# A change to a kernel

A Trainium2 kernel in raw Bass. Each change is traced through the code before it is run; then its result is given, and at the end why.

## The inputs

From the reference program:

~~~python
D_MODEL = 2048
BATCH = 1
SEQ = 256
DEPTH = 1
HEAD_DIM = 128
N_ATT_HEADS = 8
N_KV_GROUPS = 2
HEADS_PER_GROUP = N_ATT_HEADS // N_KV_GROUPS
ATT_WIDTH = N_ATT_HEADS * HEAD_DIM
KV_WIDTH = N_KV_GROUPS * HEAD_DIM
N_CONV_GROUPS = 8
CONV_WIDTH = N_CONV_GROUPS * HEAD_DIM
MIX_WIDTH = ATT_WIDTH + CONV_WIDTH
N_MIX_GROUPS = N_ATT_HEADS + N_CONV_GROUPS
N_BRANCH = 3
CMP_BLOCK = 32
CMP_STRIDE = 16
CMP_HIDDEN = 512
SLC_BLOCK = 64
N_SELECT = 16
WINDOW = 512
Q_BLOCK = 128
CONV_K = 3
PEER_HEADS = 8
N_KEYS = 128
N_EXPERTS = N_KEYS * N_KEYS
PEER_QDIM = 256
PEER_HALF = PEER_QDIM // 2
PEER_TOPK = 16
TOKEN_CHUNK = 128
ALPHA = (2.0 * DEPTH) ** 0.25
BETA = (8.0 * DEPTH) ** -0.25
LN_EPS = 1e-5
RMS_EPS = 1e-6
NEG_INF = -1e30
FORCE_BONUS = 1e4
SPLIT_SIZES = (ATT_WIDTH, KV_WIDTH, KV_WIDTH, KV_WIDTH, KV_WIDTH, KV_WIDTH, KV_WIDTH,
               N_ATT_HEADS * N_BRANCH, CONV_WIDTH, CONV_WIDTH, CONV_WIDTH)
IN_WIDTH = sum(SPLIT_SIZES)
def setup_inputs(seed: int = 0) -> dict:
    key = jax.random.key(seed)
    ks = jax.random.split(key, 24)
    L, D = DEPTH, D_MODEL
    nrm = lambda k, shape, sc: jax.random.normal(k, shape, jnp.float32) * sc
    col_scale = np.concatenate([
        np.ones(ATT_WIDTH), np.ones(KV_WIDTH), np.full(KV_WIDTH, BETA), np.ones(KV_WIDTH),
        np.full(KV_WIDTH, BETA), np.ones(KV_WIDTH), np.full(KV_WIDTH, BETA),
        np.ones(N_ATT_HEADS * N_BRANCH), np.full(CONV_WIDTH, BETA), np.ones(CONV_WIDTH),
        np.ones(CONV_WIDTH)]).astype(np.float32)
    return {
        'x': nrm(ks[0], (BATCH, SEQ, D), 1.0),
        'w_in': nrm(ks[1], (L, D, IN_WIDTH), D ** -0.5) * jnp.asarray(col_scale),
        'cmp_k_pos': nrm(ks[2], (L, CMP_BLOCK, HEAD_DIM), 0.1),
        'cmp_k_w1': nrm(ks[3], (L, CMP_BLOCK * HEAD_DIM, CMP_HIDDEN), (CMP_BLOCK * HEAD_DIM) ** -0.5),
        'cmp_k_b1': nrm(ks[4], (L, CMP_HIDDEN), 0.01),
        'cmp_k_w2': nrm(ks[5], (L, CMP_HIDDEN, HEAD_DIM), CMP_HIDDEN ** -0.5),
        'cmp_v_pos': nrm(ks[6], (L, CMP_BLOCK, HEAD_DIM), 0.1),
        'cmp_v_w1': nrm(ks[7], (L, CMP_BLOCK * HEAD_DIM, CMP_HIDDEN), (CMP_BLOCK * HEAD_DIM) ** -0.5),
        'cmp_v_b1': nrm(ks[8], (L, CMP_HIDDEN), 0.01),
        'cmp_v_w2': nrm(ks[9], (L, CMP_HIDDEN, HEAD_DIM), CMP_HIDDEN ** -0.5),
        'conv_w': nrm(ks[10], (L, CONV_K, CONV_WIDTH), 0.5),
        'head_norm_g': 1.0 + nrm(ks[11], (L, MIX_WIDTH), 0.02),
        'w_out': nrm(ks[12], (L, MIX_WIDTH, D), BETA * MIX_WIDTH ** -0.5),
        'ln1_g': 1.0 + nrm(ks[13], (L, D), 0.02),
        'ln1_b': nrm(ks[14], (L, D), 0.01),
        'w_query': nrm(ks[15], (L, D, PEER_HEADS * PEER_QDIM), D ** -0.5),
        'sub_keys': nrm(ks[16], (L, PEER_HEADS, 2, N_KEYS, PEER_HALF), PEER_HALF ** -0.5),
        'expert_u': nrm(ks[17], (L, N_EXPERTS, D), D ** -0.5),
        'expert_v': nrm(ks[18], (L, N_EXPERTS, D), BETA),
        'ln2_g': 1.0 + nrm(ks[19], (L, D), 0.02),
        'ln2_b': nrm(ks[20], (L, D), 0.01),
    }
def setup_inputs(seed=0):
    import zlib
    import numpy as np
    out = dict(_drawn_inputs(seed))
    spreads = {}
    factors = {'cmp_k_pos': 3.051, 'cmp_k_b1': 31.207, 'cmp_v_b1': 2.96, 'ln2_g': 8.508, 'ln2_b': 16.746}
    for name, (base, spread) in spreads.items():
        noise = np.random.default_rng([zlib.crc32(name.encode()), seed]).standard_normal(out[name].shape)
        drawn = base * np.exp(spread * noise) if base else spread * noise
        out[name] = __import__('jax').numpy.asarray(drawn.astype(out[name].dtype))
    for name, factor in factors.items():
        out[name] = (out[name] * factor).astype(out[name].dtype)
    return out
~~~

## The kernel

This version passes the check below. Parts that the changes do not touch are left out, as marked.

~~~python
import concourse.bass as bass
from concourse import mybir
F32 = mybir.dt.float32
F32R = mybir.dt.float32r
BF16 = mybir.dt.bfloat16
U32 = mybir.dt.uint32
ALU = mybir.AluOpType
ACT = mybir.ActivationFunctionType
AX = mybir.AxisListType
P = 128
D = 2048
SEQ = 256
KC = D // P
HD = 128
NH, NG = 8, 2
R = NH // NG
ATT_W = NH * HD
CONV_W = 1024
KV0 = ATT_W
GATE0 = KV0 + 6 * 256
U0 = GATE0 + 3 * NH
B0 = U0 + CONV_W
C0 = B0 + CONV_W
NCMP = (SEQ - 32) // 16 + 1
CHID = 512
NKEY = 128
TOPK = 16
NU = 16
RU = 8
RV = 7
AHEAD = 4
EARLY_V = 4
PH = 8
V0_PICKS = TOPK * PH
PE_PICKS = V0_PICKS + TOPK
RD = 6
FD = 40
FA = 24
ROWS = (NKEY - FD) * NKEY
LEAD = 3
G_TOK = 8
NG_T = P // G_TOK
PICKS = (P, P - TOPK)
IDS_AT = {(0, 4): 1, (8, 9): 10, (9, 1): 11, (9, 9): 12, (10, 1): 13, (10, 9): 14, (11, 1): 15}
IDS_AT.update({(n, 1): n + 1 for n in range(1, 9)})
HOT0_AT = {180 + 5 * b // 2: b for b in range(NG_T)}
HOT1_AT = {15 * TOPK + 4 + 4 * b // 3: b for b in range(9)}
HTW = SEQ + 2
TCOL = (slice(0, P), slice(P + 2, SEQ + 2))
JOBS = [(0, (0,)), (1, (0,)), (0, (1,)), (1, (1,))] + [(h, (0, 1)) for h in range(2, PH)]
QBANK = (4, 2)
SBANK = (7, 6)
ALPHA = 2.0 ** 0.25
SCALE = HD ** -0.5
LN_EPS = 1e-5
RMS_EPS = 1e-6
MASKED = 1e30
SLOPES = [2.0 ** (-8.0 * (h + 1) / NH) for h in range(NH)]
RING = 6
TILES = 22
KORD = [[0, 1, 2, 3, 8, 9, 10, 11, 4, 5, 6, 7, 12, 13, 14, 15]] + [list(range(KC))] * 3
def item_table():
    order = [("T", t, c) for t in range(2) for c in range(8)]
    for t in range(2, 10):
        for c in range(8):
            order += [("C", 8 * (t - 2) + c), ("T", t, c)]
    order += [("T", t, c) for t in range(10, TILES) for c in range(8)]
    order += [("O", j, i) for j in range(4) for i in range(KC)]
    return order
ORDER = item_table()
ITEM = {key: n for n, key in enumerate(ORDER)}
N_ITEMS = len(ORDER)
def T(t, c):
    return ITEM["T", t, c]
def C(q):
    return ITEM["C", q]
def O(j, i):
    return ITEM["O", j, i]
def done(t):
    return T(t, 7) + 1
def chunk_end(n):
    return T(n // 2, 4 * (n % 2) + 3) + 1 if n < 2 * TILES else O((n - 2 * TILES) // 4, 4 * (n % 4) + 3) + 1
def chunk_loads(n):
    return n // 4 + (n % 4 >= 2)
def kind_of(t):
    return ("c", "c", "K", "V", "Q", "Q", "C", "U", "B", "C", "U", "B", "K", "V", "Q", "Q", "C", "U", "B", "C", "U", "B")[t]
def evicted(t):
    act_tiles = [i for i in range(TILES) if kind_of(i) in "KVQC"]
    dve_tiles = [i for i in range(TILES) if kind_of(i) in "cUB"]
    return ("acc_act", act_tiles.index(t) + 1) if t in act_tiles else ("acc_dve", dve_tiles.index(t) + 1)
TAP_AT = {7: ((8, 2), (8, 3), (8, 4)), 10: ((12, 0), (12, 2), (12, 3)), 17: ((19, 0), (19, 2), (19, 3)),
          20: ((21, 5), (21, 6), (21, 7))}
def build(nc, x, w_in, cmp_k_pos, cmp_k_w1, cmp_k_b1, cmp_k_w2, cmp_v_pos, cmp_v_w1, cmp_v_b1, cmp_v_w2,
# ... lines 94 to 103 left out
    def at(name, shape, dt, offset=None):
        n = 2 if dt is BF16 else 4
        for s in shape[1:]:
            n *= s
        if offset is None:
            offset, top[0] = top[0], top[0] + (n + 31) // 32 * 32
        assert offset + n <= nc.sbuf_usable_end, name
        return nc.alloc_sbuf_tensor_at(name, shape, dt, offset=offset)
    K = 1024
# ... lines 113 to 127 left out
    def tmp(name, shape, dt=F32):
        n = 4
        for s in shape[1:]:
            n *= s
        t = at(name, shape, dt, pos[0])
        pos[0] += (n + 31) // 32 * 32
        assert pos[0] <= oc + 112 * K, name
        return t
# ... lines 136 to 186 left out
    wq_ring = [at(f"wq_ring{i}", [P, 4, 4, 512], F32, (oc + 64 * K, oc + 32 * K)[i]) for i in range(2)]
    scores = at("scores", [P, 16, 2, NKEY], F32, oc + 112 * K)
    rpos = [oc + 104 * K]
    def rtmp(name, shape, dt=F32):
        n = 4
        for s in shape[1:]:
            n *= s
        t = at(name, shape, dt, rpos[0])
        rpos[0] += (n + 31) // 32 * 32
        assert rpos[0] <= oc + 112 * K, name
        return t
    rs2 = rtmp("rs2", [P, 2, NKEY])
    t_val = rtmp("t_val", [P, 2, TOPK])
    t_idx = rtmp("t_idx", [P, 2, TOPK], U32)
# ... lines 201 to 206 left out
    eq = rtmp("eq", [P, 2, TOPK, 16])
    gb = rtmp("gb", [2, 2, 2 * NKEY])
    o_lo = top[0]
    w_lo = at("w_lo", [P, RING, 512], F32R)
    eid = at("eid", [P, NU, TOPK], U32, o_lo)
    b_val = at("b_val", [P, NU, TOPK], F32, o_lo + 1 * K)
    b_id = at("b_id", [P, 2, NU, TOPK], F32, o_lo + 2 * K)
    u_dot = at("u_dot", [P, NU, TOPK], F32, o_lo + 4 * K)
    gate = at("gate", [P, NU, TOPK], F32, o_lo + 5 * K)
# ... lines 216 to 254 left out
    psum_all = nc.alloc_psum_tensor("psum_all", [P, 8, 512], F32)
    bank = [psum_all[:, i, :] for i in range(8)]
# ... lines 257 to 266 left out
    S = {n: nc.alloc_semaphore(n) for n in names}
    s_w = [nc.alloc_semaphore(f"s_w{i}") for i in range(4)]
    s_x = [nc.alloc_semaphore(f"s_x{i}") for i in range(4)]
    s_wh = [nc.alloc_semaphore(f"s_wh{i}") for i in range(4)]
    s_w1 = [nc.alloc_semaphore(f"s_w1_{i}") for i in range(5)]
    s_wa = [nc.alloc_semaphore(f"s_wa{i}") for i in range(4)]
    s_wb = [nc.alloc_semaphore(f"s_wb{i}") for i in range(4)]
    s_u = [nc.alloc_semaphore(f"s_u{i}") for i in range(RU)]
    s_v = [nc.alloc_semaphore(f"s_v{i}") for i in range(RV)]
    s_d = [nc.alloc_semaphore(f"s_d{i}") for i in range(RD)]
    def bview(i, *shape):
        n = 1
        for s in shape:
            n *= s
        names_ = "abc"[:len(shape)]
        if len(shape) == 1:
            return bank[i][:, 0:n]
        return bank[i][:, 0:n].rearrange("p (%s) -> p %s" % (" ".join(names_), " ".join(names_)),
                                         **dict(zip(names_, shape)))
    def raw_item(n):
        key = ORDER[n]
        if key[0] == "C":
            return w1_ring[:, key[1] // 2 % 5, key[1] % 2, :]
        if key[0] == "O":
            return wo_ring[:, key[2] // 4, key[2] % 4, :]
        t, c = key[1:]
        return w_ring[:, (2 * t + c // 4) % 4, 2 * (c % 4):2 * (c % 4) + 2, :].rearrange("p k c -> p (k c)")
    def same_bank_before(n):
        before = [m for m in range(n) if JOBS[m][0] % 2 == JOBS[n][0] % 2]
        return before[-1] + 1 if before else 0
    def gb_count(n):
        return sum(1 for h, ts in JOBS[:n + 1] if 0 in ts)
    def query_done(n):
        h, ts = JOBS[n]
        if h % 2 and 1 in ts:
            return "wq_used", 2 * h + 2
        return "q_mm", sum(1 for g, us in JOBS[:n + 1] if not (g % 2 and 1 in us))
# ... lines 304 to 306 left out
    def _(sp):
        def load_x(q):
            sp.dma_start(xh[:, :, 512 * q:512 * q + 512], x_v[:, :, 512 * q:512 * q + 512]).then_inc(s_x[q], 16)
        def load_tile(n):
# ... lines 311 to 315 left out
            if kind in "KV":
                for b in range(2):
                    sp.dma_start(w_ring[:, n % 4, :, 128 * b:128 * b + 128], kv_v["KV".index(kind), g, b][:, rows, :]
                                 ).then_inc(s_w[n % 4], 16)
                return
            col = KV0 + 256 * t if t < 2 else (0, 0, 0, 256, C0, U0, B0, C0 + 256, U0 + 256, B0 + 256)[(t - 2) % 10] + 512 * g
            for m in range(2):
                sp.dma_start(w_ring[:, n % 4, 4 * m:4 * m + 4, :], win_v[:, 8 * hh + 4 * m:8 * hh + 4 * m + 4, col:col + 256]
# ... lines 324 to 331 left out
        def load_wq(j, q):
            for n in range(2):
                sp.dma_start(wq_ring[j % 2][:, q, 2 * n:2 * n + 2, :],
                             wq_v[:, 4 * q + 2 * n:4 * q + 2 * n + 2, 512 * j:512 * j + 512]
                             ).then_inc((s_wa, s_wb)[j % 2][q], 16)
# ... lines 337 to 354 left out
        for j in range(2, 4):
            for q in range(4):
                sp.wait_ge(S["wq_used"], 4 * (j - 2) + q + 1)
                load_wq(j, q)
        for f in range(FD):
            if f < RD:
                sp.wait_ge(S["dots_done"], TOPK * NU - RU + f + 1)
            else:
                sp.wait_ge(S["dense_used"], f - RD + 1)
            first = ROWS + NKEY * f
            sp.dma_start(u_slot[f % RD][:, :], expert_v[0][first:first + NKEY, :]).then_inc(s_d[f % RD], 16)
        for row, src in ((ln2g_sb, ln2_g), (ln2b_sb, ln2_b)):
            sp.dma_start(row[:, :], src.partition_broadcast(P).rearrange("p a d -> p (a d)")
# ... lines 368 to 375 left out
    def _(pool):
# ... lines 377 to 404 left out
        kw = dict(allow_small_or_imprecise_dtypes=True)
        nc.gpsimd.iota(iota_key[:, :], [[1, NKEY]], base=0, channel_multiplier=0, **kw)
        nc.gpsimd.iota(iota_row[:, :], [[1, FD]], base=NKEY - FD, channel_multiplier=0, **kw)
        nc.gpsimd.iota(dist1[:, :], [[-1, 256]], base=128, channel_multiplier=1, **kw)
        nc.gpsimd.iota(dist0[:, :], [[-1, 128]], base=0, channel_multiplier=1, **kw)
# ... lines 410 to 423 left out
        def load_w1(i):
            if i >= 5:
                pool.wait_ge(S["lo_done"], C(2 * (i - 5) + 1) + 1)
            pool.dma_start(w1_ring[:, i % 5, :, :], w1_v[i // 16][:, 2 * (i % 16):2 * (i % 16) + 2, :]
                           ).then_inc(s_w1[i % 5], 16)
# ... lines 429 to 443 left out
        def gather_u(n, k):
            m = TOPK * n + k
            if k == 0:
                pool.wait_ge(S["ids_ok"], n + 2 if n else 1)
            if m == 8:
                pool.wait_ge(S["ids_ok"], 2)
            if 2 <= m <= 6:
                pool.wait_ge(S["t1_mm"], min(m - 1, 4))
            if m >= RU:
                pool.wait_ge(S["dots_done"], m - RU + 1)
            nc.gpsimd.indirect_dma_start(out=u_slot[m % RU][:, :], out_offset=None, in_=expert_u[0],
                                         in_offset=bass.IndirectOffsetOnAxis(ap=eid[:, n, k:k + 1], axis=0)
                                         ).then_inc(s_u[m % RU], 16)
        def gather_v(n, k):
            m = TOPK * n + k
            if m == 0:
                pool.wait_ge(S["wq_used"], 12)
            if m == EARLY_V:
                pool.wait_ge(S["wq_used"], 16)
            if RV <= m < PE_PICKS + RV:
                pool.wait_ge(S["v_used"], m - RV + 1)
            if m >= PE_PICKS + RV:
                pool.wait_ge(S["v_dve"], m - RV - PE_PICKS + 1)
            src = bass.IndirectOffsetOnAxis(ap=eid[:, n, k:k + 1], axis=0)
            if n < NU - 1:
                nc.gpsimd.indirect_dma_start(out=v_slot[m % RV][:, :], out_offset=None, in_=expert_v[0], in_offset=src,
                                             bounds_check=ROWS - 1, oob_is_err=False).then_inc(s_v[m % RV], 16)
            else:
                nc.gpsimd.indirect_dma_start(out=v_slot[m % RV][:, :], out_offset=None, in_=expert_v[0], in_offset=src
                                             ).then_inc(s_v[m % RV], 16)
        for m in range(TOPK * AHEAD):
            gather_u(m // TOPK, m % TOPK)
            if m == TOPK * AHEAD - 9:
                for k in range(EARLY_V):
                    gather_v(0, k)
        sent = TOPK * AHEAD
        for m in range(EARLY_V, TOPK * NU):
            while sent < min(TOPK * NU, TOPK * AHEAD + (m + 1) * 5 // 4):
                gather_u(sent // TOPK, sent % TOPK)
                sent += 1
            if m == PE_PICKS:
                while sent < TOPK * NU:
                    gather_u(sent // TOPK, sent % TOPK)
                    sent += 1
            gather_v(m // TOPK, m % TOPK)
    @block.tensor
    def _(pe):
        def t_slot(t, c):
# ... lines 492 to 494 left out
            for kk in range(2):
                k = 2 * c + kk
                for b in range(2):
                    o = bank[t % 2][:, 256 * b:256 * b + 256]
                    half = slice(128 * b, 128 * b + 128)
                    if kind_of(t) != "V":
                        w = slice(256 * kk + 128 * b, 256 * kk + 128 * b + 128)
                        pairs = ((w_hi[:, r, w], act_hi[:, k, :]), (w_hi[:, r, w], act_lo[:, k, :]),
                                 (w_lo[:, r, w], act_hi[:, k, :]))
                    else:
                        w = slice(256 * kk, 256 * kk + 256)
                        pairs = ((act_hi[:, k, half], w_hi[:, r, w]), (act_hi[:, k, half], w_lo[:, r, w]),
# ... lines 507 to 511 left out
        def transpose_unit(u):
            if u % 2 == 0:
                pe.wait_ge(s_x[u // 2], 16)
            if u >= 4:
                pe.wait_ge(S["tr_lo"], u - 3)
            for kk in range(2):
                for t in range(2):
                    col = 128 * (2 * u + kk)
                    ins = nc.tensor.transpose(bank[4 + u % 4][:, 256 * kk + 128 * t:256 * kk + 128 * t + 128],
                                              xh[:, t, col:col + 128], ident[:, :])
            ins.then_inc(S["tr_done"], 1)
# ... lines 523 to 536 left out
        def hid_sum(kv):
            pe.wait_ge(S["hraw_ok"], kv + 1)
            nc.tensor.matmul(bank[(2, 4)[kv]][0:30, :], ident[0:62, 32:62], hraw[0:62, kv, :], start=False, stop=True,
                             skip_group_check=True).then_inc(S["hsum_mm"], 1)
        def hid_transposes():
            pe.wait_ge(S["hid_ready"], 2)
            for kv in range(2):
                for m in range(4):
                    o = bank[5][:, 128 * kv + 32 * m:128 * kv + 32 * m + 30]
                    ins = nc.tensor.transpose(o, hid[0:30, kv, 128 * m:128 * m + 128], ident[0:30, 0:30])
            ins.then_inc(S["hidT_mm"], 1)
        def compressed():
            pe.wait_ge(S["hidT_ok"], 1)
            pe.wait_ge(S["s_cw2"], 32)
            for m in range(4):
                nc.tensor.matmul(bank[6][:, 0:30], w2[:, 0, m, :], hidT[:, 0, m, 0:30], start=(m == 0), stop=(m == 3))
            for g in range(NG):
                for m in range(4):
                    ins = nc.tensor.matmul(bank[7][0:NCMP, 128 * g:128 * g + 128], hidT[:, 1, m, 15 * g:15 * g + 15],
                                           w2[:, 1, m, :], start=(m == 0), stop=(m == 3))
            ins.then_inc(S["cmp_mm"], 1)
        def gate_logits():
            pe.wait_ge(S["gw_ready"], 1)
            for k in range(KC):
                nc.tensor.matmul(bank[3][0:56, 0:SEQ], gw_hl[:, k, 0:56], act_hi[:, k, :], start=(k == 0), stop=False,
                                 skip_group_check=True)
                ins = nc.tensor.matmul(bank[3][0:24, 0:SEQ], gw_hl[:, k, 0:24], act_lo[:, k, :], start=False,
                                       stop=(k == KC - 1), skip_group_check=True)
            ins.then_inc(S["gate_mm"], 1)
        def gate_transposes():
            pe.wait_ge(S["graw_ok"], 1)
            for t in range(2):
                ins = nc.tensor.transpose(bank[7][:, 64 * t:64 * t + 56], g_raw[0:56, 128 * t:128 * t + 128], ident[0:56, 0:56])
            ins.then_inc(S["gateT_mm"], 1)
# ... lines 571 to 588 left out
        def transpose_probs(g, r):
            pe.wait_ge(S["probs_ready"], R * g + r + 1)
            for b in range(2):
                for c in range(2):
                    nc.tensor.transpose(bank[4][:, 256 * b + 128 * c:256 * b + 128 * c + 128],
                                        sc1[:, b, 128 * c:128 * c + 128], ident[:, :])
            for b in range(2):
                nc.tensor.transpose(bank[5][:, 128 * b:128 * b + 128], sc0[:, b, :], ident[:, :])
            for t in range(2):
                ins = nc.tensor.transpose(bank[5][0:16, 256 + 128 * t:384 + 128 * t], scc[:, t, :], ident[:, :])
            ins.then_inc(S["pt_done"], 1)
# ... lines 600 to 613 left out
        def mean_square(n, ready):
            pe.wait_ge(S["squared"], ready)
            nc.tensor.matmul(bank[2 + n][:, :], ones[:, :], sq[:, 2 * n:2 * n + 2, :].rearrange("p a t -> p (a t)"),
                             start=True, stop=True).then_inc(S["norm_mm"], 1)
        def out_item(j, i):
            n = O(j, i)
            k = KORD[j][i]
            acc = (6, 0)[j % 2]
            pe.wait_ge(S["lo_done"], n + 1)
            for b in range(2 if j < 3 else 1):
                half = slice(128 * b, 128 * b + 128)
                for m, (st, mv) in enumerate(((mix_hi, w_hi), (mix_hi, w_lo), (mix_lo, w_hi))):
                    ins = nc.tensor.matmul(bank[acc + b][:, :], st[:, k, half], mv[:, n % RING, :], start=(i == 0 and m == 0),
                                           stop=(i == KC - 1 and m == 2))
            ins.then_inc(S["slot_used"], 1)
        def t1_item(i):
            ins = nc.tensor.matmul(bank[1][:, :], mixr[:, i, :], wo_ring[:, i // 4, i % 4, :], start=(i == 0),
                                   stop=(i == KC - 1))
            if i % 4 == 3:
                ins.then_inc(S["t1_mm"], 1)
        def transpose_row(t, k0, k1, b):
            for k in range(k0, k1):
                ins = nc.tensor.transpose(bank[b][:, 128 * (k - k0):128 * (k - k0) + 128],
                                          xh[:, t, 128 * k:128 * k + 128], ident[:, :])
            ins.then_inc(S["yt_mm"], 1)
# ... lines 639 to 652 left out
        def scores_of(n):
            h, ts = JOBS[n]
            b = h % 2
            pe.wait_ge(S["qp_ok"], n + 1)
            if 0 in ts:
                for c in range(2):
                    ins = nc.tensor.matmul(bank[QBANK[b] + c][0:2, 384:512], qp[:, b, c, P:P + 2], skT[:, 2 * h + c, :],
                                           start=True, stop=True, skip_group_check=True)
                ins.then_inc(S["gb_mm"], 1)
            if same_bank_before(n):
                pe.wait_ge(S["score_ok"], same_bank_before(n))
            for t in ts:
                for c in range(2):
                    nc.tensor.matmul(bank[SBANK[b]][:, 256 * t + 128 * c:256 * t + 128 * c + 128], qp[:, b, c, TCOL[t]],
                                     skT[:, 2 * h + c, :], start=(t == ts[0] and c == 0), stop=False,
                                     skip_group_check=True)
            pe.wait_ge(S["gb_ok"], gb_count(n))
            pe.wait_ge(S["stT_ok"], 2 if 1 in ts else 1)
            for t in ts:
                ins = nc.tensor.matmul(bank[SBANK[b]][:, 256 * t:256 * t + 256], stT[0:2, t, :], gb[0:2, b, :],
                                       start=False, stop=True, skip_group_check=True)
            ins.then_inc(S["score_mm"], 1)
        pe.wait_ge(S["s_ident"], 1)
        units = (4, 4, 6, 6, 8, 8, 8, 8)
        for c in range(8):
            for u in range(units[c - 1] if c else 0, units[c]):
                transpose_unit(u)
            pe.wait_ge(S["tr_lo"], c + 1)
# ... lines 681 to 720 left out
        for j in range(4):
# ... lines 722 to 724 left out
            elif j == 1:
                for t in (20, 21):
                    pe.wait_ge(S[evicted(t)[0]], evicted(t)[1])
            else:
                pe.wait_ge(S["acc_dve"], 2 + 4 * NG + j - 1)
            if j == 1:
# ... lines 731 to 775 left out
        def transpose_stats(t, b):
            pe.wait_ge(S["std_ok"], t + 1)
            pe.wait_ge(S["mean_ok"], t + 1)
            nc.tensor.transpose(bank[b][0:2, 0:P], st2[:, t, :], ident[:, :]).then_inc(S["st_mm"], 1)
# ... lines 780 to 789 left out
        transpose_row(1, 4, 8, 1)
        pe.wait_ge(S["hT_act"], 2)
        transpose_row(1, 8, 12, 0)
        pe.wait_ge(S["hT_act"], 3)
        transpose_row(1, 12, 16, 1)
        pe.wait_ge(S["hT_act"], 4)
        transpose_stats(1, 0)
        pe.wait_ge(S["hT_act"], 5)
        for n in range(2, len(JOBS)):
            pe.wait_ge(S["qp_ok"], same_bank_before(n))
            pe.wait_ge(S["gb_ok"], gb_count(same_bank_before(n) - 1))
            for c in range(2):
                for k in range(KC):
                    query_mm(n, c, k)
                if c == 0 and n > 2:
                    scores_of(n - 1)
        scores_of(len(JOBS) - 1)
        def pick_transposes(t):
            pe.wait_ge(S["coef_ok"], (PH, NU - 1)[t])
            n = PICKS[t]
            units = slice(PH * t, PH * t + n // TOPK)
            for i, src in enumerate((b_id[:, 0, units, :], b_id[:, 1, units, :], b_val[:, units, :])):
                ins = nc.tensor.transpose(bank[(2, 6)[t]][0:n, P * i:P * i + P], src.rearrange("p n k -> p (n k)"), ident[:, :])
            ins.then_inc(S["pick_mm"], 1)
        def dense_rows(t, b):
            g, n = NG_T * t + b, PICKS[t]
            pe.wait_ge(S["hot_ok"], g + 1)
            if g >= 2:
                pe.wait_ge(S["dense_ok"], g - 1)
            for i in range(G_TOK):
                ins = nc.tensor.matmul(bank[4 * t + g % 2][:, FD * i:FD * i + FD], hot2[0:n, g % 2, i, :], hot1[0:n, g % 2, i, :],
                                       start=True, stop=True, skip_group_check=True)
            ins.then_inc(S["dense_mm"], 1)
        def dense_mm(t, f):
            src = dense0[:, f, :] if t == 0 else dense1[f >= FA][:, f - FA * (f >= FA), :]
            for q in range(4):
                ins = nc.tensor.matmul(bank[(4 if t == 0 else 0) + q][:, :], src, u_slot[f % RD][:, 512 * q:512 * q + 512],
                                       start=False, stop=(f == FD - 1))
                if f == FD - 1:
                    ins.then_inc(S[("t0_sum", "t1_sum")[t]], 1)
            if t and f < FD - RD:
                ins.then_inc(S["dense_used"], 1)
        for m in range(PE_PICKS):
            n, k = divmod(m, TOPK)
            if k == 0:
                pe.wait_ge(S["diag_ok"], n + 1)
            if m == 80:
                pick_transposes(0)
            if m % 2 and 93 <= m < 93 + 2 * NG_T:
                dense_rows(0, (m - 93) // 2)
            if m == V0_PICKS:
                for q in range(4):
                    ins = nc.tensor.matmul(bank[4 + q][:, :], ident_a[:, :], xh[:, 0, 512 * q:512 * q + 512],
                                           start=False, stop=True)
                ins.then_inc(S["t0_part"], 1)
                pe.wait_ge(S["dense_ok"], NG_T)
            pe.wait_ge(s_v[m % RV], 16 * (m // RV + 1))
            for q in range(4):
                ins = nc.tensor.matmul(bank[(4 if n < PH else 0) + q][:, :], diag[:, n % 2, k, :],
                                       v_slot[m % RV][:, 512 * q:512 * q + 512], start=(m in (0, V0_PICKS)), stop=False)
            ins.then_inc(S["v_used"], 1)
        pe.wait_ge(S["part_ok"], 1)
        pick_transposes(1)
        for b in range(NG_T):
            dense_rows(1, b)
        pe.wait_ge(S["dense_ok"], 2 * NG_T)
        for q in range(4):
            nc.tensor.matmul(bank[4 + q][:, :], ident[:, :], sum0[:, 512 * q:512 * q + 512], start=True, stop=False)
        for f in range(FD + LEAD):
            if f < FD:
                pe.wait_ge(s_d[f % RD], 16 * (f // RD + 1))
                dense_mm(0, f)
            if f >= LEAD:
                dense_mm(1, f - LEAD)
    @block.scalar
    def _(act):
        at_item = [0]
        def hi_to(end):
            while at_item[0] < end:
                n = at_item[0]
                key = ORDER[n]
                if key[0] == "C":
# ... lines 872 to 876 left out
                elif key[2] % 4 == 0:
                    m = 2 * key[1] + key[2] // 4 if key[0] == "T" else 2 * TILES + 4 * key[1] + key[2] // 4
                    act.wait_ge(s_w[m % 4], 32 * chunk_loads(m))
                if n >= RING:
# ... lines 881 to 883 left out
        def transpose_hi(u):
            act.wait_ge(S["tr_done"], u + 1)
            nc.scalar.activation(act_hi[:, 2 * u:2 * u + 2, :], bview(4 + u % 4, 2, SEQ), ACT.Copy
                                 ).then_inc(S["tr_hi"], 1)
        def tile_out(t, dst, src, scale=1.0):
            act.wait_ge(S["slot_used"], done(t))
            nc.scalar.activation(dst, src, ACT.Copy, scale=scale).then_inc(S["acc_act"], 1)
# ... lines 891 to 903 left out
        def block_hi(kv):
            act.wait_ge(S["blk_raw"], kv + 1)
            nc.scalar.activation(blk_hl[:, kv, :, 0:30], blk[:, :, :], ACT.Copy).then_inc(S["blk_hi_ok"], 1)
        def hidden_raw(kv):
            act.wait_ge(S["hid_mm"], kv + 1)
            nc.scalar.activation(hraw[0:62, kv, :], bank[(2, 4)[kv]][0:62, :], ACT.Copy).then_inc(S["hraw_ok"], 1)
        def hidden(kv):
            act.wait_ge(S["hsum_mm"], kv + 1)
            nc.scalar.activation(hid[0:30, kv, :], bank[(2, 4)[kv]][0:30, :], ACT.Gelu_apprx_tanh
                                 ).then_inc(S["hid_ready"], 1)
# ... lines 914 to 928 left out
        def probs_out(g, r):
            act.wait_ge(S["pt_done"], R * g + r + 1)
            nc.scalar.activation(pT1[:, :, :, :].rearrange("p b c t -> p (b c t)"), bank[4][:, :], ACT.Copy
                                 ).then_inc(S["pt_act"], 1)
        def att_out(g, r):
            act.wait_ge(S["o_done"], R * g + r + 1)
            if g and r == 0:
                act.wait_ge(S["mix_ready"], 1)
            nc.scalar.activation(y_sb[:, r, :], bank[6][:, 0:SEQ], ACT.Copy).then_inc(S["y_att"], 1)
        def square(n, convs):
            if convs:
                act.wait_ge(S["y_conv"], convs)
            else:
                act.drain()
            nc.scalar.activation(sq[:, 2 * n:2 * n + 2, :], y_sb[:, 2 * n:2 * n + 2, :], ACT.Square
                                 ).then_inc(S["squared"], 1)
        def log_rms(n, count):
            act.wait_ge(S["norm_mm"], count)
            nc.scalar.activation(sq[:, 2 * n:2 * n + 2, :], bview(2 + n, 2, SEQ), ACT.Ln, bias=eps[:, 0:1])
        def inverse_rms(n):
            nc.scalar.activation(sq[:, 2 * n:2 * n + 2, :], sq[:, 2 * n:2 * n + 2, :], ACT.Exp, scale=-0.5
                                 ).then_inc(S["rms_ok"], 1)
        def table_of(func):
            act.drain()
            nc.scalar.activation(warm[:, :], eps[:, 0:1], func)
        def mix_att(g):
            act.wait_ge(S["mixf_ready"], (1, 2)[g])
            nc.scalar.activation(mix_hi[:, R * g:R * g + R, :], y_sb[:, 0:4, :], ACT.Copy).then_inc(S["mix_hi_ok"], 1)
        def mix_conv(g, b0, b1, count):
            act.wait_ge(S["mixf_ready"], count)
            nc.scalar.activation(mix_hi[:, NH + R * g + b0:NH + R * g + b1, :], y_sb[:, 4 + b0:4 + b1, :], ACT.Copy
                                 ).then_inc(S["mix_hi_ok"], 1)
# ... lines 961 to 971 left out
        for t in range(2, TILES):
            for c in range(8):
                hi_to(T(t, c))
                if c == (2 if t < 10 else 5) and kind_of(t - 1) in "KVQC":
                    evict(t - 1)
                if (t, c) == (3, 7):
# ... lines 978 to 1065 left out
        def row_out(t, k0, k1, b, ready):
            act.wait_ge(S["yt_mm"], ready)
            for k in range(k0, k1):
                ins = nc.scalar.activation(hT[:, k, TCOL[t]], bank[b][:, 128 * (k - k0):128 * (k - k0) + 128], ACT.Copy,
                                           scale=lncol[:, k:k + 1])
            ins.then_inc(S["hT_act"], 1)
        def root_of(t):
            act.wait_ge(S["var_ok"], t + 1)
            nc.scalar.activation(st2[:, t, 1:2], lnmv[:, t, 1:2], ACT.Sqrt, bias=eps[:, 1:2]).then_inc(S["std_ok"], 1)
        def stats_out(t, b):
            act.wait_ge(S["st_mm"], t + 1)
            nc.scalar.activation(stT[0:2, t, :], bank[b][0:2, 0:P], ACT.Copy).then_inc(S["stT_ok"], 1)
        def query_out(n):
            h, ts = JOBS[n]
            b = h % 2
            cols = slice(0 if 0 in ts else P + 2, SEQ + 2 if 1 in ts else P + 2)
            sem, count = query_done(n)
            act.wait_ge(S[sem], count)
            nc.scalar.activation(qp[:, b, :, cols], psum_all[:, QBANK[b]:QBANK[b] + 2, cols], ACT.Copy
                                 ).then_inc(S["qp_ok"], 1)
        def gb_out(n):
            b = JOBS[n][0] % 2
            act.wait_ge(S["gb_mm"], gb_count(n))
            nc.scalar.activation(gb[0:2, b, :].rearrange("p (c n) -> p c n", c=2),
                                 psum_all[0:2, QBANK[b]:QBANK[b] + 2, 384:512], ACT.Copy).then_inc(S["gb_ok"], 1)
        def score_out(n):
            h, ts = JOBS[n]
            act.wait_ge(S["score_mm"], n + 1)
            if h == 3:
                act.wait_ge(S["h1_ok"], 1)
            nc.scalar.activation(scores[:, 2 * h + ts[0]:2 * h + ts[-1] + 1, :, :],
                                 bview(SBANK[h % 2], 2, 2, NKEY)[:, ts[0]:ts[-1] + 1, :, :], ACT.Copy
                                 ).then_inc(S["score_ok"], 1)
        row_out(0, 12, 14, 3, 4)
# ... lines 1100 to 1103 left out
        score_out(0)
        def expo_gate(n):
            act.wait_ge(S["ids_ok"], n + 2)
            nc.scalar.activation(b_val[:, n, :], b_val[:, n, :], ACT.Exp, bias=n_max[:, n:n + 1],
                                 scale=lnrs[:, n // PH:n // PH + 1], accum_out=g_sum[:, n:n + 1]).then_inc(S["exp_ok"], 1)
        def gelu_unit(n):
            act.wait_ge(S["dots_done"], TOPK * (n + 1))
            nc.scalar.activation(u_dot[:, n, :], u_dot[:, n, :], ACT.Gelu_apprx_tanh).then_inc(S["gelu_ok"], 1)
        def diagonals(n):
            act.wait_ge(S["coef_ok"], n + 1)
            if n >= 2:
                act.wait_ge(S["v_used"], TOPK * (n - 1))
            for k in range(TOPK):
                ins = nc.scalar.activation(diag[:, n % 2, k, :], ident[:, :], ACT.Copy, scale=gate[:, n, k:k + 1])
            ins.then_inc(S["diag_ok"], 1)
        def root(t):
            act.wait_ge(S["var2_ok"], t + 1)
            nc.scalar.activation(l2rs[:, t:t + 1], l2mv[:, t, 1:2], ACT.Sqrt, bias=eps2[:, 0:1]
                                 ).then_inc(S["std2_ok"], 1)
# ... lines 1123 to 1129 left out
        for n in range(2, len(JOBS)):
# ... lines 1131 to 1134 left out
            if n in (5, 7, 8):
                expo_gate((5, 7, 8).index(n))
                gelu_unit((5, 7, 8).index(n))
        def picks_out(t):
            act.wait_ge(S["pick_mm"], t + 1)
            n = PICKS[t]
            nc.scalar.activation(pickT[0:n, t, :, :].rearrange("p a t -> p (a t)"), bank[(2, 6)[t]][0:n, 0:3 * P], ACT.Copy
                                 ).then_inc(S["pick_ok"], 1)
        def dense_out(t, b):
            g = NG_T * t + b
            act.wait_ge(S["dense_mm"], g + 1)
            cols = slice(G_TOK * b, G_TOK * b + G_TOK)
            src = bview(4 * t + g % 2, G_TOK, FD)
            if t == 0:
                nc.scalar.activation(dense0[:, :, cols].rearrange("p f t -> p t f"), src, ACT.Copy
                                     ).then_inc(S["dense_ok"], 1)
            else:
                nc.scalar.activation(dense1[0][:, :, cols].rearrange("p f t -> p t f"), src[:, :, 0:FA], ACT.Copy)
                nc.scalar.activation(dense1[1][:, :, cols].rearrange("p f t -> p t f"), src[:, :, FA:FD], ACT.Copy
                                     ).then_inc(S["dense_ok"], 1)
        def unit(n):
            expo_gate(n)
            gelu_unit(n)
        act.wait_ge(S["eps2_ok"], 1)
        unit(3)
        diagonals(0)
        diagonals(1)
        unit(4)
        diagonals(2)
        unit(5)
        diagonals(3)
        unit(6)
        unit(7)
        diagonals(4)
        unit(8)
        diagonals(5)
        unit(9)
        diagonals(6)
        picks_out(0)
        unit(10)
        for b in range(NG_T):
            if b == 2:
                diagonals(7)
            if b in (5, 11):
                unit(11 + b // 11)
            if b == 11:
                diagonals(8)
            dense_out(0, b)
        act.wait_ge(S["t0_part"], 1)
        for q in range(4):
            ins = nc.scalar.activation(sum0[:, 512 * q:512 * q + 512], bank[4 + q][:, :], ACT.Copy)
        ins.then_inc(S["part_ok"], 1)
        unit(13)
        unit(14)
        expo_gate(15)
        picks_out(1)
        for b in range(NG_T):
            if b == 10:
                gelu_unit(15)
            dense_out(1, b)
        for t in range(2):
            root(t)
    @block.vector
    def _(dve):
        V = nc.vector
        at_item = [0]
        def lo_to(end):
            while at_item[0] < end:
                n = at_item[0]
                dve.wait_ge(S["hi_done"], n + 1)
                V.tensor_tensor(w_lo[:, n % RING, :], raw_item(n), w_hi[:, n % RING, :].bitcast(F32), ALU.subtract
                                ).then_inc(S["lo_done"], 1)
                at_item[0] += 1
        def transpose_lo(u):
            dve.wait_ge(S["tr_hi"], u + 1)
            V.tensor_tensor(act_lo[:, 2 * u:2 * u + 2, :], bview(4 + u % 4, 2, SEQ),
                            act_hi[:, 2 * u:2 * u + 2, :].bitcast(F32), ALU.subtract).then_inc(S["tr_lo"], 1)
        def blocks(kv):
            dve.wait_ge(S["slot_used"], done(kv))
            for g in range(NG):
                for hh in range(2):
                    src = bank[kv][:, 256 * g + 16 * hh:256 * g + 16 * hh + 240].rearrange("p (n s) -> p s n", s=16)
                    add = params[:, 40 + 32 * kv + 16 * hh:56 + 32 * kv + 16 * hh].unsqueeze(2).to_broadcast([P, 16, NCMP])
                    V.tensor_tensor(blk[:, 16 * hh:16 * hh + 16, 15 * g:15 * g + 15], src, add, ALU.add)
            dve.drain().then_inc(S["blk_raw"], 1)
            dve.drain().then_inc(S["acc_dve"], 1)
        def blocks_lo(kv):
            dve.wait_ge(S["blk_hi_ok"], kv + 1)
            V.tensor_tensor(blk_hl[:, kv, :, 32:62], blk[:, :, :], blk_hl[:, kv, :, 0:30].bitcast(F32), ALU.subtract
                            ).then_inc(S["blk_ready"], 1)
            dve.drain()
# ... lines 1226 to 1253 left out
        def probs_out(g, r):
            dve.wait_ge(S["pt_done"], R * g + r + 1)
            V.tensor_copy(pT0[:, :, :], bview(5, 2, 128))
            V.tensor_copy(pTc[0:16, :, :], bank[5][0:16, 256:512].rearrange("p (t n) -> p t n", t=2)
                          ).then_inc(S["pt_dve"], 1)
        def conv_in(t):
            dve.wait_ge(S["slot_used"], done(t))
            dve.wait_ge(S["acc_act"], evicted(t - 1)[1])
            V.tensor_tensor(cu[:, :, 2:SEQ + 2], bview(t % 2, 2, SEQ), c_sb[:, :, :], ALU.mult
                            ).then_inc(S["acc_dve"], 1)
            dve.drain()
        def conv_tap(t, tap):
            g, pair = (t - 2) // 10, (t - 2) % 10 // 8
            for b in range(2):
                w = params[:, 8 * tap + R * g + 2 * pair + b:8 * tap + R * g + 2 * pair + b + 1]
                if tap == 0:
                    V.tensor_scalar(cv[:, b, :], cu[:, b, 0:SEQ], w, None, ALU.mult)
                else:
                    V.scalar_tensor_tensor(cv[:, b, :], cu[:, b, tap:tap + SEQ], w, cv[:, b, :], ALU.mult, ALU.add)
            dve.drain()
        def conv_out(t):
            pair = (t - 2) % 10 // 9
            dve.wait_ge(S["slot_used"], done(t))
            V.tensor_tensor(y_sb[:, 4 + 2 * pair:6 + 2 * pair, :], bview(t % 2, 2, SEQ), cv[:, :, :], ALU.mult)
            dve.drain().then_inc(S["acc_dve"], 1)
            dve.drain().then_inc(S["y_conv"], 1)
        def normed(g, n, count):
            dve.wait_ge(S["rms_ok"], count)
            for b in range(2 * n, 2 * n + 2):
                col = 24 + NH * (b // 4) + R * g + b % 4
                V.scalar_tensor_tensor(y_sb[:, b, :], y_sb[:, b, :], params[:, col:col + 1], sq[:, b, :],
                                       ALU.mult, ALU.mult)
        def lo_att(g, count):
            dve.wait_ge(S["mix_hi_ok"], count)
            V.tensor_tensor(mix_lo[:, R * g:R * g + R, :], y_sb[:, 0:4, :], mix_hi[:, R * g:R * g + R, :].bitcast(F32),
                            ALU.subtract)
        def lo_conv(g, b0, b1, count):
            dve.wait_ge(S["mix_hi_ok"], count)
            c = NH + R * g
            V.tensor_tensor(mix_lo[:, c + b0:c + b1, :], y_sb[:, 4 + b0:4 + b1, :], mix_hi[:, c + b0:c + b1, :].bitcast(F32),
                            ALU.subtract)
        def out_rows(j):
            acc = (6, 0)[j % 2]
            dve.wait_ge(S["slot_used"], O(j, KC - 1) + 1)
            for b in range(2):
                cols = xh[:, b, 512 * j:512 * j + 512]
                ins = V.scalar_tensor_tensor(cols, cols, ALPHA, bank[acc + b][:, :], ALU.mult, ALU.add)
            ins.then_inc(S["acc_dve"], 1)
            dve.drain()
            for b in range(2):
                V.bn_stats(lnst[:, b, j, :], xh[:, b, 512 * j:512 * j + 512])
# ... lines 1305 to 1323 left out
        for t in range(2, TILES):
            for c in range(8):
                lo_to(T(t, c))
                first = 2 if t < 10 else 5
                if t > 2 and c == first and kind_of(t - 1) == "U":
                    conv_in(t - 1)
# ... lines 1330 to 1398 left out
        def row_t0(j):
            dve.wait_ge(S["yt_mm"], j + 1)
            V.tensor_tensor(hT[:, 4 * j:4 * j + 4, TCOL[0]], bview((2, 3, 2)[j], 4, P),
                            lncol[:, 4 * j:4 * j + 4].unsqueeze(2).to_broadcast([P, 4, P]), ALU.mult
                            ).then_inc(S["hT_dve"], 1)
        def mix_raw(k0, k1):
            V.tensor_tensor(mixr[:, k0:k1, :], mix_hi[:, k0:k1, P:SEQ].bitcast(F32), mix_lo[:, k0:k1, P:SEQ].bitcast(F32),
                            ALU.add)
# ... lines 1407 to 1425 left out
        def last_row(t):
            cols = xh[:, t, 1536:2048]
            V.scalar_tensor_tensor(cols, cols, ALPHA, bank[t][:, :], ALU.mult, ALU.add).then_inc(S["row3_ok"], 1)
            dve.drain()
            V.bn_stats(lnst[:, t, 3, :], cols)
        def mean_of(t):
            dve.drain()
            V.bn_aggr(lnmv[:, t, :], lnst[:, t, :, :])
            dve.drain().then_inc(S["var_ok"], 1)
            V.tensor_scalar(st2[:, t, 0:1], lnmv[:, t, 0:1], -1.0, None, ALU.mult).then_inc(S["mean_ok"], 1)
        def inverse_std(t):
            dve.wait_ge(S["std_ok"], t + 1)
            V.reciprocal(lnrs[:, t:t + 1], st2[:, t, 1:2])
            dve.drain()
        def token_major(t, half):
            if half == 0:
                V.scalar_tensor_tensor(xh[:, t, :], xh[:, t, :], lnmv[:, t, 0:1], ln_g[:, :], ALU.subtract, ALU.mult)
            else:
                V.scalar_tensor_tensor(xh[:, t, :], xh[:, t, :], lnrs[:, t:t + 1], ln_b[:, :], ALU.mult, ALU.add)
            dve.drain()
# ... lines 1446 to 1454 left out
        def first_ids():
# ... lines 1456 to 1486 left out
            for a in range(2):
                V.tensor_reduce(b_id[:, a, 0, 0:8], eq[:, a, 0:8, 0:8], AX.X, ALU.add)
            dve.drain()
            V.scalar_tensor_tensor(eid[:, 0, 0:8], b_id[:, 0, 0, 0:8], float(NKEY), b_id[:, 1, 0, 0:8], ALU.mult, ALU.add
                                   ).then_inc(S["ids_ok"], 1)
        def ids(n):
            t, h = divmod(n, PH)
            if 1 <= n < PH:
                dve.wait_ge(S["score_ok"], h + 1 if h < 2 else h + 3)
            src = scores[:, 2 * h + t, :, :]
            for a in range(2):
# ... lines 1498 to 1536 left out
            dve.drain()
            V.tensor_reduce(b_id[:, :, n, :], eq[:, :, :, :], AX.X, ALU.add)
            dve.drain()
            new = slice(0 if n else 8, TOPK)
            V.scalar_tensor_tensor(eid[:, n, new], b_id[:, 0, n, new], float(NKEY), b_id[:, 1, n, new], ALU.mult, ALU.add
                                   ).then_inc(S["ids_ok"], 1)
        def dot(n, k):
            m = TOPK * n + k
            dve.wait_ge(s_u[m % RU], 16 * (m // RU + 1))
            V.scalar_tensor_tensor(u_slot[m % RU][:, :], u_slot[m % RU][:, :], 1.0, xh[:, n // PH, :], ALU.mult, ALU.mult,
                                   accum_out=u_dot[:, n, k:k + 1]).then_inc(S["dots_done"], 1)
        def gates_of(n):
            dve.wait_ge(S["exp_ok"], n + 1)
            V.reciprocal(g_inv[:, n:n + 1], g_sum[:, n:n + 1])
            dve.wait_ge(S["gelu_ok"], n + 1)
            dve.drain()
            V.scalar_tensor_tensor(b_val[:, n, :], u_dot[:, n, :], g_inv[:, n:n + 1], b_val[:, n, :], ALU.mult, ALU.mult)
            dve.drain()
            V.scalar_tensor_tensor(gate[:, n, :], b_id[:, 0, n, :], float(NKEY - FD) if n < NU - 1 else float(NKEY),
                                   b_val[:, n, :], ALU.is_lt, ALU.mult).then_inc(S["coef_ok"], 1)
        def hot_rows(t, b):
            g, n = NG_T * t + b, PICKS[t]
            cols = slice(G_TOK * b, G_TOK * b + G_TOK)
            if b == 0:
                dve.wait_ge(S["pick_ok"], t + 1)
            if g >= 2:
                dve.wait_ge(S["dense_mm"], g - 1)
            row, key, coef = (pickT[0:n, t, i, cols].unsqueeze(2) for i in range(3))
            V.tensor_tensor(hot1[0:n, g % 2, :, :], iota_row[0:n, :].unsqueeze(1).to_broadcast([n, G_TOK, FD]),
                            row.to_broadcast([n, G_TOK, FD]), ALU.is_equal)
            V.tensor_tensor(hot2[0:n, g % 2, :, :], iota_key[0:n, :].unsqueeze(1).to_broadcast([n, G_TOK, NKEY]),
                            key.to_broadcast([n, G_TOK, NKEY]), ALU.is_equal)
            dve.drain()
            V.tensor_tensor(hot1[0:n, g % 2, :, :], hot1[0:n, g % 2, :, :], coef.to_broadcast([n, G_TOK, FD]), ALU.mult
                            ).then_inc(S["hot_ok"], 1)
        def add_row(m):
            n, k = divmod(m, TOPK)
            dve.wait_ge(s_v[m % RV], 16 * (m // RV + 1))
            V.scalar_tensor_tensor(xh[:, 1, :], v_slot[m % RV][:, :], gate[:, n, k:k + 1], xh[:, 1, :], ALU.mult, ALU.add)
            dve.drain().then_inc(S["v_dve"], 1)
        def stats_of(t):
            dve.drain()
            V.bn_aggr(l2mv[:, t, :], l2st[:, t, :, :])
            dve.drain().then_inc(S["var2_ok"], 1)
        def root_inverse(t):
            dve.wait_ge(S["std2_ok"], t + 1)
            V.reciprocal(l2rs[:, t:t + 1], l2rs[:, t:t + 1])
            dve.drain()
        V.memset(eps2[:, :], LN_EPS).then_inc(S["eps2_ok"], 1)
        first_ids()
        dve.wait_ge(S["s_lnb"], 16)
        token_major(0, 1)
        ids(0)
        for n in range(NU):
            for k in range(TOPK):
                dot(n, k)
                if (n, k) == (0, 1):
                    dve.wait_ge(S["t1_mm"], 4)
                    last_row(1)
                    mean_of(1)
                if (n, k) in IDS_AT:
                    ids(IDS_AT[n, k])
                if (n, k) == (0, 8):
                    inverse_std(1)
                    dve.wait_ge(S["yt_mm"], 9)
                    for half in range(2):
                        token_major(1, half)
                    dve.drain().then_inc(S["h1_ok"], 1)
                if n and k == (10 if n < NU - 1 else 2):
                    gates_of(n - 1)
                m = TOPK * n + k
                if m in HOT0_AT:
                    hot_rows(0, HOT0_AT[m])
                if m in HOT1_AT:
                    hot_rows(1, HOT1_AT[m])
        for b in range(len(HOT1_AT), NG_T):
            hot_rows(1, b)
        V.tensor_scalar(xh[:, 1, :], xh[:, 1, :], ALPHA, None, ALU.mult)
        dve.drain()
        for m in range(PE_PICKS, TOPK * NU):
            if m == PE_PICKS + TOPK:
                gates_of(NU - 1)
            if m == TOPK * NU - 10:
                for q in range(4):
                    dve.wait_ge(S["t0_sum"], q + 1)
                    V.bn_stats(l2st[:, 0, q, :], bank[4 + q][:, :])
                stats_of(0)
            if m == TOPK * NU - 8:
                dve.wait_ge(S["s_ln2row"], 32)
                root_inverse(0)
# ... lines 1627 to 1629 left out
                V.scalar_tensor_tensor(y0[:, :], y0[:, :], l2rs[:, 0:1], ln2b_sb[:, :], ALU.mult, ALU.add
                                       ).then_inc(S["final_ok"], 1)
            if m == TOPK * NU - 3:
                dve.wait_ge(S["t1_sum"], 4)
                V.tensor_tensor(xh[:, 1, :], xh[:, 1, :], psum_all[:, 0:4, :].rearrange("p a b -> p (a b)"), ALU.add)
# ... lines 1635 to 1647 left out
_INS = ['x', 'w_in', 'cmp_k_pos', 'cmp_k_w1', 'cmp_k_b1', 'cmp_k_w2', 'cmp_v_pos', 'cmp_v_w1', 'cmp_v_b1',
        'cmp_v_w2', 'conv_w', 'head_norm_g', 'w_out', 'ln1_g', 'ln1_b', 'w_query', 'sub_keys', 'expert_u',
        'expert_v', 'ln2_g', 'ln2_b']
def kernel(**inputs):
# ... lines 1652 to 1657 left out
    for name in _INS:
        a = _np.ascontiguousarray(inputs[name])
        arrays[f"in_{name}_dram"] = a
        args.append(nc.dram_tensor(f"in_{name}_dram", a.shape, _mybir.dt.from_np(a.dtype), kind="ExternalInput").ap())
    out = nc.dram_tensor("out_0_dram", (1, SEQ, D), _mybir.dt.float32, kind="ExternalOutput").ap()
# ... lines 1663 to 1666 left out
~~~

## The check

Each version is built for the chip and then run in the instruction-level simulator with its race detector on. The run must end, and the outputs must be finite and agree with the reference within bounds. A version can fail by a data race, a semaphore race, a deadlock, NaN or inf, wrong values, a read of memory that it has not written, or a refusal by the build. The simulator fills memory that was never written with NaN and refuses most reads of bytes that still belong to an earlier tile.

## Change 1, to the kernel above

~~~diff
--- before.py
+++ after.py
@@ -36,15 +36,16 @@
 RD = 6
 FD = 40
 FA = 24
+ROWS1_AT = [133, 134, 136, 137, 138, 140, 141, 142]
 ROWS = (NKEY - FD) * NKEY
 LEAD = 3
 G_TOK = 8
 NG_T = P // G_TOK
-PICKS = (P, P - TOPK)
+PICKS = (P, P - 2 * TOPK)
 IDS_AT = {(0, 4): 1, (8, 9): 10, (9, 1): 11, (9, 9): 12, (10, 1): 13, (10, 9): 14, (11, 1): 15}
 IDS_AT.update({(n, 1): n + 1 for n in range(1, 9)})
 HOT0_AT = {180 + 5 * b // 2: b for b in range(NG_T)}
-HOT1_AT = {15 * TOPK + 4 + 4 * b // 3: b for b in range(9)}
+HOT1_AT = {14 * TOPK + 5 + 7 * b // 4: b for b in range(NG_T)}
 HTW = SEQ + 2
 TCOL = (slice(0, P), slice(P + 2, SEQ + 2))
 JOBS = [(0, (0,)), (1, (0,)), (0, (1,)), (1, (1,))] + [(h, (0, 1)) for h in range(2, PH)]
@@ -465,7 +466,7 @@
             if m >= PE_PICKS + RV:
                 pool.wait_ge(S["v_dve"], m - RV - PE_PICKS + 1)
             src = bass.IndirectOffsetOnAxis(ap=eid[:, n, k:k + 1], axis=0)
-            if n < NU - 1:
+            if n < NU - 2:
                 nc.gpsimd.indirect_dma_start(out=v_slot[m % RV][:, :], out_offset=None, in_=expert_v[0], in_offset=src,
                                              bounds_check=ROWS - 1, oob_is_err=False).then_inc(s_v[m % RV], 16)
             else:
@@ -805,7 +806,7 @@
                     scores_of(n - 1)
         scores_of(len(JOBS) - 1)
         def pick_transposes(t):
-            pe.wait_ge(S["coef_ok"], (PH, NU - 1)[t])
+            pe.wait_ge(S["coef_ok"], (PH, NU - 2)[t])
             n = PICKS[t]
             units = slice(PH * t, PH * t + n // TOPK)
             for i, src in enumerate((b_id[:, 0, units, :], b_id[:, 1, units, :], b_val[:, units, :])):
@@ -843,14 +844,17 @@
                                            start=False, stop=True)
                 ins.then_inc(S["t0_part"], 1)
                 pe.wait_ge(S["dense_ok"], NG_T)
+            if m == V0_PICKS + 4:
+                pe.wait_ge(S["part_ok"], 1)
+                pick_transposes(1)
+            if m in ROWS1_AT:
+                dense_rows(1, ROWS1_AT.index(m))
             pe.wait_ge(s_v[m % RV], 16 * (m // RV + 1))
             for q in range(4):
                 ins = nc.tensor.matmul(bank[(4 if n < PH else 0) + q][:, :], diag[:, n % 2, k, :],
                                        v_slot[m % RV][:, 512 * q:512 * q + 512], start=(m in (0, V0_PICKS)), stop=False)
             ins.then_inc(S["v_used"], 1)
-        pe.wait_ge(S["part_ok"], 1)
-        pick_transposes(1)
-        for b in range(NG_T):
+        for b in range(8, NG_T):
             dense_rows(1, b)
         pe.wait_ge(S["dense_ok"], 2 * NG_T)
         for q in range(4):
@@ -1185,13 +1189,14 @@
             ins = nc.scalar.activation(sum0[:, 512 * q:512 * q + 512], bank[4 + q][:, :], ACT.Copy)
         ins.then_inc(S["part_ok"], 1)
         unit(13)
-        unit(14)
+        expo_gate(14)
         expo_gate(15)
         picks_out(1)
         for b in range(NG_T):
-            if b == 10:
-                gelu_unit(15)
+            if b == 7:
+                gelu_unit(14)
             dense_out(1, b)
+        gelu_unit(15)
         for t in range(2):
             root(t)
     @block.vector
@@ -1552,7 +1557,7 @@
             dve.drain()
             V.scalar_tensor_tensor(b_val[:, n, :], u_dot[:, n, :], g_inv[:, n:n + 1], b_val[:, n, :], ALU.mult, ALU.mult)
             dve.drain()
-            V.scalar_tensor_tensor(gate[:, n, :], b_id[:, 0, n, :], float(NKEY - FD) if n < NU - 1 else float(NKEY),
+            V.scalar_tensor_tensor(gate[:, n, :], b_id[:, 0, n, :], float(NKEY - FD) if n < NU - 2 else float(NKEY),
                                    b_val[:, n, :], ALU.is_lt, ALU.mult).then_inc(S["coef_ok"], 1)
         def hot_rows(t, b):
             g, n = NG_T * t + b, PICKS[t]
@@ -1602,7 +1607,7 @@
                     for half in range(2):
                         token_major(1, half)
                     dve.drain().then_inc(S["h1_ok"], 1)
-                if n and k == (10 if n < NU - 1 else 2):
+                if n and k == (10 if n < NU - 2 else 2):
                     gates_of(n - 1)
                 m = TOPK * n + k
                 if m in HOT0_AT:
~~~

### Trace

1. Hunks in order.
 - Constants: `ROWS1_AT` is new, `PICKS[1]` goes from 112 to 96, and `HOT1_AT` becomes 16 entries from 229.
 - `gather_v`: the bounds check now covers n < 14 only.
 - `pick_transposes(1)`: `coef_ok` target 15 becomes 14.
 - PE pick loop: `pick_transposes(1)` (bank 6) at m = 132, eight `dense_rows(1, b)` (banks 4, 5) inside it, and b = 8..15 after it.
 - ACT: `gelu_unit(14)` moves to b == 7, `gelu_unit(15)` behind the loop.
 - DVE: the full-gate threshold and the early `gates_of` place both move to `NU - 2`.

2. Constants by hand. `PE_PICKS` = 144 and `V0_PICKS` = 128. `229 + 7*b//4` gives 229, 230, 232, 234, 236, 237, 239, 241, 243, 244, 246, 248, 250, 251, 253, 255: sixteen distinct keys, all below 256. The trailing `range(len(HOT1_AT), NG_T)` is therefore empty, and each block of token tile 1 is built exactly once. On PE, 8 indices plus `range(8, NG_T)` also cover 16 blocks, in ascending order.

3. Is each pick of units 8..15 counted once? Token tile 1's dense part now takes units 8..13, 6*16 = 96 picks. For these, `gate` keeps only rows below 88 and the gather is bounded at `ROWS - 1`. Unit 14 takes threshold 128, so every pick passes `is_lt`, and its gather has no bound. Three places use `NU - 2` alike (gather, gate, coef count), and `PICKS` matches. The sum is unchanged apart from rounding order.

4. Shapes. The three transposes write `bank[6][0:96, ...]`, `picks_out` reads `[0:96, 0:384]`, and `hot_rows` and `dense_rows` use `[0:96]`. Rows 96..127 are neither written nor read for t = 1. No stale rows enter the product.

5. Are b_id and b_val ready at m = 132? `coef_ok` ≥ 14 means `gates_of(0)` to `gates_of(13)`. With n = 14 the test picks k == 2, so `gates_of(13)` follows dot 226. It waits for `gelu_ok` 14, from `unit(13)`, which needs 224 dots and sits behind `t0_part`. PE issues that at m = 128, before m = 132. ACT's `expo_gate(14)` and `(15)` write units 14 and 15 of `b_val`, disjoint from the slice 8..13.

6. Can PE's stall at 132 starve DVE of u rows? With `v_used` = 132, Pool passes `gather_v(138)` and stops in 139; before that it sends 64 + 140*5//4 = 239 u gathers. Dot 226 is among them, and u's own wait is `dots_done` ≥ m - 7. The cycle does not form.

7. DVE stops next at dot 229: `hot_rows(1, 0)` waits `pick_ok` 2. PE gets to 132 once v 131 has landed; before `gather_v(131)` Pool needs u 0..228, the last of which waits for 222 dots. ACT reaches `picks_out(1)` after `expo_gate(15)`, whose `ids_ok` 17 was met at (11, 1). All are available with 230 dots done.

8. Middle trips. Block b = 2 at dot 232 waits `dense_mm` 17, from PE at m = 133, needing v 132 and thus u 0..229 (222 dots). Block 7 at 241 waits `dense_mm` 22, from b = 5 at m = 140, needing v 139 and u 0..238 (231 dots). Block 9 at 244 waits 24, from b = 7 at m = 142. Block 10 at 246 waits 25, from b = 8 after the loop, needing v 143 and u 0..243 (236 dots). In the other direction, PE at m = 136 wants `hot_ok` 19 (dot 232); Pool stalls in v 143 only after sending 64 + 180 = 244. At m = 137 Pool reaches `PE_PICKS` and sends all the rest as dots allow. Both directions make progress.

9. Does ACT's `gelu_unit(14)` at b == 7 block the chain? It wants 240 dots. Dot 239 is done before DVE enters block 6, and block 6 waits only for `dense_mm` 21 (b = 4), which needs `dense_ok` 19, from b = 2. `gates_of(14)` at dot 242 needs this gelu, behind `dense_out(1, 6)`; that needs b = 6 at m = 141, `hot_ok` 23 (after dot 239) and `dense_ok` 21. Those precede dot 242, so the wait ends.

10. Last trip: block 15 at dot 255 waits `dense_mm` 30. `gelu_unit(15)` follows `dense_out(1, 15)` and needs 256 dots. Its consumer `gates_of(15)` runs at m = 160 of the add loop, after DVE has issued hot block 15. Nothing ACT needs for `gelu_unit(15)` lies behind it.

11. PSUM. At m ≥ 128 the picks accumulate in banks 0..3. Token tile 0's partial sums in banks 4..7 are copied before `part_ok`, and PE waits `S["part_ok"], 1` before writing bank 6 and then 4, 5. The Trainium skill's PSUM page limits `first_mm` clearing to the written bank and its quadrants, so `start=True` in banks 4, 5 leaves the open groups in 0..3 alone. `dense_rows` waits `dense_ok` ≥ g - 1: block 18 waits for 17, which is block 16's copy out of bank 4. The sum0 matmuls still wait for `dense_ok` 32.

12. SBUF slots. `hot1`/`hot2` slot g % 2: g = 16 waits `dense_mm` 15, that is block 14's reads; g = 31 waits 30. Both reuses are ordered.

13. Is `dense1`, now written while PE still reads `diag` slot 0 (n = 8, to m = 143), sharing bytes with something live? Its address lies in left-out lines. In the passing code it was already written from dot 244 on, beside live u and v slots, so those eight and seven slots are not candidates. `scores` has had its last read at `ids(15)`, dot 177, long before block 16. An overlap with `diag` cannot be excluded from the printed lines, and nothing printed shows one.

14. Later readers: `add_row` for n = 14 uses `gate` from `gates_of(14)`, issued at dot 242, before the add loop begins. SP's dense loads still wait for `dots_done`, and PE's final loop order is as it was.

15. Weighing: the counts, queue depths and banks close on every trip run. The riskiest new access is `dense_rows(1, b)` into banks 4 and 5 inside the pick loop, closed by `pe.wait_ge(S["part_ok"], 1)` at m = 132. The remaining doubt is the unseen placement of `dense1`. A pass is the forecast.

Verdict before the run: it passes the check (chance of passing: 82 in 100).

### Result

The version passed the check. It also gave the right result on a Trainium2 chip.

## Why change 1 passed

A near version failed with a data race:

~~~text
PsumBankConflict: PSUM bank conflict (core 0): PE WRITE(psum_all) and the earlier Activation READ(psum_all) both use PSUM bank 4, partitions 0-31, and nothing orders them: the earlier instruction is Activation instruction #682 and engine PE is only synchronized with Activation instructions through #680.
Prior Instruction I-9241 : ACT Activation out=[dt.float32@dense1b_141_set:[[2048, 128], [1, 8], [128, 16]]] in=[dt.float32@psum_all_set+2072:[[4096, 128], [40, 8], [1, 16]], 0, 1, 0] func=ActivationFunctionType.Copy  update:S[dense_ok]++1
[cut]
~~~

From that version to this one:

~~~diff
--- before.py
+++ after.py
@@ -37,4 +37,5 @@
 FD = 40
 FA = 24
+ROWS1_AT = [133, 134, 136, 137, 138, 140, 141, 142]
 ROWS = (NKEY - FD) * NKEY
 LEAD = 3
@@ -847,6 +848,6 @@
                 pe.wait_ge(S["part_ok"], 1)
                 pick_transposes(1)
-            if m > V0_PICKS + 4 and m % 4 != 3:
-                dense_rows(1, (m - V0_PICKS - 5) * 3 // 4)
+            if m in ROWS1_AT:
+                dense_rows(1, ROWS1_AT.index(m))
             pe.wait_ge(s_v[m % RV], 16 * (m // RV + 1))
             for q in range(4):
~~~

The easiest place to break is the list of picks at which PE issues `dense_rows(1, b)`. Its guard, `pe.wait_ge(S["dense_ok"], g - 1)`, assumes every block comes once and in order: bank `4 * t + g % 2` is free once block g - 2 has been copied.

`ROWS1_AT.index(m)` gives 0 to 7 once each at the eight listed m, and `range(8, NG_T)` the rest. So g = 18 waits for count 17, block 16's copy out of bank 4; blocks 16 and 17 are covered by `part_ok`.

The near version's `(m - V0_PICKS - 5) * 3 // 4` yields 0, 0, 2, 3, 3, 5, 6, 6 at m = 133, 134, 136, 137, 138, 140, 141, 142. Block 0 is issued twice. The second issue again waits only for `dense_ok` 15, so it can write bank 4 while ACT still copies the first.

The message fits: ACT #682 reads `psum_all_set+2072`, bank 4 from column 24 (`FA`), and its `dense1b` output carries no column offset, hence block 0. The PE write can only be the repeat at m = 134, since block 2's write waits for that copy's own increment and every later PE write to bank 4 waits for a higher count.

The deciding wait rule comes from the code. The Trainium skill's PSUM page says a TensorE write and a ScalarE read on one bank and quadrant at once raise an error.

The trace in hindsight. The forecast was right. Step 2 (each of the 16 blocks once, ascending) with step 11 (g = 18 waits for 17) decided it.

Step 7 is false in one number: "the last of which waits for 222 dots". For u 228, `m - RU + 1` is 228 - 8 + 1 = 221. Its conclusion stands, because 230 dots are done there.

The other recounted values hold, among them 239 and 244 u gathers, dots 226 and 242, and `dense_mm` 17, 22, 24, 25, 30.

Step 13 rested on left-out lines for the address of `dense1` and left an overlap with `diag` open. The simulator pass settles that no race was found there in this run; the right result on the chip was reported separately.

To carry over. When a PSUM ring is guarded by a count derived from the block index, as in `dense_ok` ≥ g - 1, and the issue points are moved into another loop, evaluate the index at every trip to confirm each block comes exactly once and in order.
